# A change to a kernel

A Trainium2 kernel in raw Bass. Each change is traced through the code before it is run; then its result is given, and at the end why.

## The inputs

From the reference program:

~~~python
D_MODEL = 2048
BATCH = 1
SEQ = 256
DEPTH = 1
NSA_HEADS = 8
NSA_KV_HEADS = 2
NSA_GROUP = NSA_HEADS // NSA_KV_HEADS
HEAD_DIM = 128
NSA_DIM = NSA_HEADS * HEAD_DIM
NSA_KV_DIM = NSA_KV_HEADS * HEAD_DIM
CMP_BLOCK = 32
CMP_STRIDE = 16
SEL_BLOCK = 64
SEL_TOPK = 16
WINDOW = 512
WIN_Q_BLOCK = 128
SEL_Q_BLOCK = 64
ROPE_THETA = 10000.0
FORCE_SCORE = 1e9
DN_HEADS = 8
DN_HEAD_DIM = 128
DN_DIM = DN_HEADS * DN_HEAD_DIM
DN_CHUNK = 64
CONV_K = 4
D_FF = -(-(8 * D_MODEL) // (3 * 256)) * 256
NORM_EPS = 1e-6
NEG_INF = -1e30
IN_SPLITS = (NSA_DIM, 6 * NSA_KV_DIM, 3 * NSA_HEADS, 3 * DN_DIM, DN_DIM, DN_HEADS, DN_HEADS, 2 * D_MODEL)
N_IN = sum(IN_SPLITS)
D_MIX = D_MODEL
RWKV_HEAD = 64
RWKV_WIDTH = D_MIX // 2
RWKV_HEADS = RWKV_WIDTH // RWKV_HEAD
DECAY_LORA = 64
AAA_LORA = 64
GATE_LORA = 160
GN_EPS = 64e-5
QK_NOPE = 128
QK_ROPE = 64
V_HEAD = 128
MLA_WIDTH = D_MIX - RWKV_WIDTH
MLA_HEADS = MLA_WIDTH // V_HEAD
Q_LORA = 512
KV_LORA = 512
Q_BLOCK = 128
CONV_W = 3
def setup_inputs(seed=0):
    out = dict(first_inputs(seed))
    for name, value in second_inputs(seed + 1).items():
        if name != "x":
            out[name + "_2"] = value
    return out
def setup_inputs(seed=0):
    import zlib
    import numpy as np
    out = dict(_drawn_inputs(seed))
    spreads = {}
    factors = {'norm1_w': 3.36,
     'dn_norm_w': 6.308,
     'cmp_pe_k': 8.0,
     'cmp_pe_v': 8.0,
     'norm2_w': 3.164,
     'rwkv_w2_2': 30.72,
     'rwkv_k_k_2': 13.705,
     'rwkv_gn_w_2': 10.665,
     'rwkv_gn_b_2': 29.752,
     'mla_q_norm_g_2': 8.0,
     'mla_kv_norm_g_2': 5.349,
     'ffn_conv_b_2': 18.685,
     'rwkv_k_a_2': 2.95,
     'ffn_norm_g_2': 4.994}
    for name, (base, spread) in spreads.items():
        noise = np.random.default_rng([zlib.crc32(name.encode()), seed]).standard_normal(out[name].shape)
        drawn = base * np.exp(spread * noise) if base else spread * noise
        out[name] = jnp.asarray(drawn.astype(out[name].dtype))
    for name, factor in factors.items():
        out[name] = (out[name] * factor).astype(out[name].dtype)
    return out
~~~

## The kernel

This version passes the check below. Parts that the changes do not touch are left out, as marked.

~~~python
import itertools
from contextlib import ExitStack
import numpy as np
import concourse.bass as bass
from concourse import mybir
F32 = mybir.dt.float32
F32R = mybir.dt.float32r
I32 = mybir.dt.int32
ALU = mybir.AluOpType
ACT = mybir.ActivationFunctionType
AX = mybir.AxisListType
MUL, ADD, SUB, MAX = ALU.mult, ALU.add, ALU.subtract, ALU.max
# ... lines 13 to 15 left out
RING = 6
HIGH = 4
AHEAD = 3
# ... lines 19 to 82 left out
        self.sem, self.known, self.n, self.at = sem, known, 0, {}
    def inc(self, *name):
        self.n += 1
        if name:
            assert name not in self.at, name
            self.at[name] = self.n
        return 1
    def after(self, *name):
        return 1 if self.known is None else self.known[name]
# ... lines 92 to 140 left out
def plan(banks):
# ... lines 142 to 160 left out
    def dn(g, first=0, past=4):
        for n, base in enumerate((DQ0, DQ0 + 1024, DQ0 + 2048, DZ0)):
# ... lines 163 to 166 left out
    def kv(key, j):
# ... lines 168 to 181 left out
    kv("kc", 0)
    p.here("kc")
    kv("vc", 1)
    kv("ks", 2)
    kv("kw", 4)
    p.here("kw")
    rows("vs", (), "w_in", 16, list(range(KV0 + 768, KV0 + 1024)))
# ... lines 189 to 191 left out
    cmp("vc", "cmp_w1_v")
    p.here("cmpv")
    rows("vw", (), "w_in", 16, list(range(KV0 + 1280, KV0 + 1536)))
    p.here("vw")
# ... lines 196 to 229 left out
    last = list(range(RK0 + 256, RK0 + 288)) + [-1] * 32 + list(range(CQ0 + 1024, CQ0 + 1088))
    for j, cl in enumerate((C128(RK0), C128(RK0 + 128), last)):
# ... lines 232 to 272 left out
        before = self.freed.get(b)
# ... lines 274 to 295 left out
def arrange(main, sides):
# ... lines 297 to 299 left out
    queue = {(e, s): [(n, i) for n, (_, parts, _) in enumerate(steps) for i, (x, _) in enumerate(parts) if x.strip("+") == e]
# ... lines 301 to 307 left out
    def behind(parts, i):
        plain = [j for j, p in enumerate(parts) if p[0][0] != "+"]
        return [j for j, p in enumerate(parts)
# ... lines 311 to 363 left out
        start, last = behind(parts, i)
# ... lines 365 to 376 left out
def build(nc, known=None):
# ... lines 378 to 383 left out
    for i, u in enumerate(units):
# ... lines 385 to 387 left out
    order = {m: k for k, m in enumerate(split_)}
# ... lines 389 to 393 left out
    with ctx:
# ... lines 395 to 430 left out
        ps = [ctx.enter_context(nc.psum_tensor(f"ps{i}", [128, 512], F32)) for i in range(8)]
# ... lines 432 to 436 left out
        npe, nact, ndve = count("s_nsa_pe"), count("s_nsa_act"), count("s_nsa_dve")
# ... lines 438 to 473 left out
        vs, vw = ar.take(2, 256), ar.take(2, 256)
        kc = ar.take(32)
        vc = ar.take(2, 128)
# ... lines 477 to 513 left out
        ar.at = mark1 + 64 * SEQ
        tb = ar.take(4, SEQ)
        gp = ar.take(4, 258)
        cb = ar.take(4, SEQ)
        ub = ar.take(4, SEQ)
        ar.at = (ar.at + 31) // 16 * 16
        sqs, acc = ar.take(2, 512), ar.take(512)
        ar.at = mark1
        lw0 = ar.take(1024)
        lw12 = yT_[:, 8 * SEQ:16 * SEQ]
        lw = [lw0, lw12[:, 0:1024], lw12[:, 1024:2048]]
        cos_at = u_at + ar.at
        cos2, sin2 = ar.take(SEQ), ar.take(SEQ)
        lh = ar.take(4, SEQ)
        posi = sb("posi", SEQ, I32, at=u_at + ar.at)
        lat_at = u_at + ar.at
        cqT, ckvT, kpe = ar.take(4, SEQ), ar.take(4, SEQ), ar.take(2, SEQ)
        mxb2, smb2 = ar.take(2, 4), ar.take(2, 4)
        ws = []
        ws0 = ar.at
        raw_at = u_at + ar.at
        for _ in range(STREAMS):
            w = {}
            w["raw"] = [ar.take(3, 257) for _ in range(2)]
            a0 = ar.at
            w["LD"], w["C"], w["E"], w["KK"], w["A"], w["F"] = [ar.take(SEQ) for _ in range(6)]
            end = ar.at
            ar.at = a0
            w["X"], w["XT"], w["Y"] = [ar.take(4, 128) for _ in range(3)]
            assert ar.at == end
            w["rk"], w["g"], w["bon"] = [ar.take(SEQ) for _ in range(3)]
            lraw = shaped(U_[:, ar.at:ar.at + 771], 3, 257)
            w["AR"] = ar.take(2, 2, 128)
            w["B"], w["K"] = ar.take(SEQ), ar.take(SEQ)
            w["P1"], w["P2"] = ar.take(4, 256), ar.take(4, 256)
            w["Vp"] = ar.take(2, 2, 128)
            w["SAp"] = ar.take(2, 128)
            w["G"] = ar.take(128)
            w["Br"], w["Kr"] = ar.take(128), ar.take(128)
            w["S"] = ar.take(128)
            w["em"] = ar.take(4)
            ws.append(w)
        shift = ar.take(SEQ)
        y_high = [[yh_at[k // 8] + SEQ * (k % 8) for k in range(16)],
                  [raw_at + SEQ * k for k in range(2)] + [cos_at + SEQ * k for k in range(2)]
                  + [u_at + mark1 + SEQ * k for k in range(4)] + [lat_at + SEQ * k for k in range(8)]]
        qn, qp, kn = flat[:, 0:8, :], flat[:, 8:12, :], flat[:, 16:24, :]
        vm = shaped(hx_[:, 24 * SEQ:32 * SEQ], 2, 1024)
        rpt = flat[:, 12:14, :]
        Sm = [hx_[:, 12 * SEQ:16 * SEQ], ckvT.rearrange("p a b -> p (a b)")]
        PTm = [shaped(cqT[:, 2 * j:2 * j + 2, :].rearrange("p a b -> p (a b)"), 4, 128) for j in range(2)]
        def P(m):
            return m
        def need(key, *more):
            return [("data", index[key])] + list(more)
        sides = {"gates": [(n, x, need(("dn", 0, 0, 1))) for n, *x in GATES]}
        ready_ = [("gates", len(GATES))]
        names = [n for n, *_ in DELTA]
        sides["cv"] = [(f"conv{j}", [("DVE", 3.0)], need(("dn", g, j, 1), *ready_) + ([("dn", (g - 1) * len(names) + names.index("blk"))] if g else []))
                       for g in range(4) for j in range(3)]
        sides["dn"] = [(n, x, [("cv", 3 * g + 3)] if n == "tanh" else need(("dn", g, 3, 1)) if n == "z" else [])
                       for g in range(4) for n, *x in DELTA]
        sides["nsa"] = [(f"rq{g}", ROPE1, need(("q", 2 * g + 1), *ready_)) for g in range(4)] \
            + [("rkc", ROPE1, need(("kc", 1))), ("Bkc", [("DVE", 2.9)], []), ("rks", ROPE1, need(("ks", 1))), ("rkw", ROPE1, need(("kw", 1)))]
        for x in ("kc", "vc"):
            if x == "vc":
                sides["nsa"].append(("Bvc", [("DVE", 2.9)], need((x, 1))))
            sides["nsa"] += [("h" + x, [("PE", 0.2), ("DVE", 1.1)], need(("cmp" + x,))), ("t" + x, [("ACT", 1.0), ("DVE", 0.2)], []),
                             ("c" + x, [("PE", 0.4), ("ACT", 0.4)], [])]
        nsa_names = [n for n, _, _ in sides["nsa"]]
        turns_ = {}
        for name, first, count_, branches in (("nsa", [("nsa", len(sides["nsa"]))], 12, 3),
                                              ("mla", [("mla", 7)], 4, 1)):
            for s in range(2):
                sides[f"{name}{s}"] = []
            for t in range(count_):
                side, n = sides[f"{name}{t % 2}"], t // branches
                i, br = n % 2, t % branches
                small = name == "nsa" and br == 0
                last = (0.0, 0.0, (2.7, 4.4)[i])[br] if name == "nsa" else (0.9, 1.8)[i]
                for n_, *x in turn(16 if small else 128 * (i + 1), 1 if name == "nsa" else 2, last):
                    needs = list(first) if t < 2 and n_ == "s" else []
                    if name == "mla" and t == 1 and n_ == "s":
                        needs += need(("uv", 3))
                    if n_ == "t" and n:
                        needs.append(turns_[name, "o", n - 1])
                    if n_ == "o" and name == "nsa":
                        needs += [turns_[name, "t", t - 1], turns_[name, "t", t - 2]] + need(("vw",))
                    if n_ == "o" and name == "mla":
                        needs += need(("uv", 3)) + [(f"rw{r}", (8 // STREAMS - 1) * len(RECUR) + 1) for r in range(STREAMS)]
                    side.append((n_, x, needs))
                    turns_[name, "o" if n_ == "o" else "t", n if n_ == "o" else t] = (f"{name}{t % 2}", len(side))
        sides["lora"] = [("lora1", [("DVE", 3.2), ("ACT", 2.4)], need(("lora", 2))), ("lora2", [("DVE", 1.0)], [])]
        sides["trig"] = [("cast", [("DVE", 2.5)], need(("rw", 2, 0))), ("sin0", [("DVE", 1.5)], []), ("sin1", [("DVE", 1.5), ("ACT", 1.8)], []),
                         ("cos0", [("DVE", 1.1)], []), ("cos1", [("DVE", 1.9), ("ACT", 1.8)], [])]
        sides["xs"] = [("xs", [("DVE", 0.95)], need(("rw", 7, 2))) for _ in range(8)]
        sides["mx"] = [("mix", [("POOL", 2.8)], need(("rw", q, j))) for q in range(8) for j in range(3)]
        for s in range(STREAMS):
            of = {"lw": [("lora", 2)], "fin": [("mla", 4)]}
            sides[f"rw{s}"] = [(n, x, [("mx", 3 * q + 3)] if n == "dec" else of.get(n, []) if n != "fin" or q >= 4 else [])
                               for q in range(s, 8, STREAMS) for n, *x in RECUR]
        lat = [("lsq", [("DVE", 1.2)]), ("lat", [("PE", 1.8), ("ACT", 1.7), ("DVE", 3.8)])]
        sides["mla"] = [(n, x, need(("lat", 7))) for n, x in lat + lat] \
            + [("rq0", ROPE, need(("uq", 11))), ("rq1", ROPE, []), ("rk", [("PE", 0.5), ("DVE", 2.1)], need(("uk", 7)))]
        taken = [n for n, *_ in RECUR].index("rows") + 1
        needs = {units[index[("cmpkc",)]].first(): [("nsa", nsa_names.index("Bkc") + 1)],
                 units[index[("cmpvc",)]].first(): [("nsa", nsa_names.index("Bvc") + 1)],
                 units[index[("q", 7)]].first(): [("gates", 1)],
                 mark["uq"]: [("mla", 4)]}
        halves_at = {}
        for x, block_, t, of in (("up0", 0, 0, turns_["nsa", "o", 3]), ("up1", 0, 8, ("dn", len(sides["dn"]))),
                                 ("out1", 1, 8, turns_["mla", "o", 3])):
            for j in range(4):
                halves_at[mark[x] - 4 + j] = [(block_, t + 2 * j, [of])]
        for x, t, of in (("uv", 0, [("rw0", 2 * len(RECUR) + taken), ("rw1", len(RECUR))]),
                         ("uv", 2, [("rw0", 2 * len(RECUR)), ("rw1", 2 * len(RECUR)), ("mla", 7)]),
                         ("out1", 4, [(f"rw{s}", 3 * len(RECUR) + 1) for s in range(STREAMS)]),
                         ("out1", 6, [(f"rw{s}", 4 * len(RECUR)) for s in range(STREAMS)])):
            halves_at.setdefault(mark[x] + {0: 0, 2: 1, 4: -1, 6: 0}[t], []).append((1, t, of))
        halved = {mark[x]: (mark[x] - 1, 0) for x in ("up0", "up1", "out1")}
        halved[mark["out0"]] = mark["uv"] + 1, 0
        halved[mark["out1"] + 1] = mark["out1"], 2
        for g in range(2, 4):
            needs[units[index[("dn", g, 0, 0)]].first()] = [("cv", 3 * (g - 2) + 3)]
            needs[units[index[("dn", g, 3, 0)]].first()] = [("dn", (g - 2) * len(names) + names.index("z") + 1)]
        for q in range(2 * STREAMS, 8):
            needs[units[index[("rw", q, 0)]].first()] = [(f"rw{q % STREAMS}", (q // STREAMS - 2) * len(RECUR) + taken)]
        def one_half(u):
            return u.kind in ("cmpkc", "cmpvc", "vs", "vw", "uv", "uq", "uk")
        def sums_x(u):
            return u.kind in ("wo", "down", "wout")
        work = {"PE": [], "ACT": [], "DVE": [], "POOL": []}
        last = {}
        before = {}
        for u in units:
            before[u.i] = last.get(u.bank)
            last[u.bank] = u.i
        for m, (name, _, kt, cl) in enumerate(blocks):
            if len(cl) == 128 and name not in WHOLE or name.startswith("cmp"):
                cost = [TILE33 if name in WHOLE else TILE] * kt
            elif len(cl) == 256 and kt == 4 and mark["uq"] <= m and not mark["uv"] <= m < mark["out0"]:
                cost = [TILE4 if name in WHOLE else TILE] * 8
            else:
                cost = [(2 * TILE4 if name in WHOLE else ROWS) * kt]
            starts, ends = p.starts.get(m, []), p.ends.get(m, [])
            for k, c in enumerate(cost):
                first = [u for u in starts if u.parts[0][3] // 128 * kt == k or len(cost) == 1]
                of = [("lo", m)] if k == 0 and m in order and m >= AHEAD else []
                of += [("parts", halved[m][0])] if m in halved and k == halved[m][1] else []
                of += (needs.get(m, []) if k == 0 else []) + [("free", before[u.i]) for u in first if before[u.i] is not None]
                gives = [("used", m)] if k == len(cost) - 1 else []
                gives += [("end", u.i) for u in ends if k == len(cost) - 1 or len(ends) == 2 and u is ends[0] and k == kt - 1]
                work["PE"].append((m + k / len(cost), c, of, gives))
        for m in range(M + 3):
            ends = p.ends.get(m - 1, [])
            own = [u for u in ends if not sums_x(u)]
            both_ = [u for u in ends if not one_half(u)]
            later = [u.kind for u in p.ends.get(m - 2, [])]
            work["ACT"].append((m - 0.5, 0.4 * len(own) + 0.4 * (later.count("mg") + later.count("up")), [("end", u.i) for u in own] + [("data", u.i) for u in p.ends.get(m - 2, []) if u.kind == "mg"],
# ... lines 673 to 681 left out
            of = [("used", x - RING)] if split_too and x >= RING else []
            of += [("used", split_[order[x] - HIGH])] if split_too and order[x] >= HIGH else []
            work["ACT"].append((m, 1.06 * n + hold, of + [k for h in halves_at.get(m, []) for k in h[2]], [("hi", x)]))
# ... lines 685 to 708 left out
        def place_of(u):
# ... lines 710 to 723 left out
            if u.kind in ("q", "kc", "vc", "ks", "kw"):
                return {"q": qT, "kc": kcT, "vc": vcT, "ks": ksT, "kw": kwT}[u.kind][:, key[0], :]
# ... lines 726 to 733 left out
        def normed(u):
            return u.kind in ("gates", "dn", "q", "kc", "vc", "ks", "kw", "mg", "gate", "fup", "lora", "rw", "lat")
# ... lines 736 to 743 left out
        def _(e):
            def mm(out, l, r, start, stop):
                return e.matmul(out, l, r, start=start, stop=stop)
# ... lines 747 to 799 left out
            def main():
                e.wait_ge(s_c0, 16)
                last = {}
                for u in units:
# ... lines 804 to 806 left out
                    for n, (m, k0, kt, off) in enumerate(u.parts):
# ... lines 808 to 824 left out
                        if u.kind in ("vs", "vw", "uv"):
# ... lines 826 to 840 left out
                        else:
                            for k in range(kt):
# ... lines 843 to 854 left out
                                if u.kind == "wout":
                                    for n_, half in enumerate(moving(u, k0 + k)):
# ... lines 857 to 862 left out
                        if off + 128 >= nc_ or u.kind in ("vs", "vw", "uv"):
# ... lines 864 to 982 left out
                    e.wait_ge(dpool.sem, dpool.after("kg", g))
                    for h in range(2):
                        i = mm(ps[b][:, 128 * h:128 * h + 128], Kg[:, h, :], Sd[:, h, :], True, True)
                    i.then_inc(dpe.sem, dpe.inc("kgs", g))
                    yield "kgs"
                    b = take(dact, "vn1", g)
                    e.wait_ge(ddve.sem, ddve.after("rr1", g))
                    for h in range(2):
                        i = mm(ps[b][:, 128 * h:128 * h + 128], DT[:, 2 * h + 1, :], Rr[:, h, :], True, True)
                    i.then_inc(dpe.sem, dpe.inc("r1", g))
                    yield "r1"
                    b = take(dact, "oc", g)
                    e.wait_ge(dact.sem, dact.after("vn1", g))
                    for m in range(4):
                        o = ps[b][:, 128 * m:128 * m + 128]
                        if m % 2:
                            mm(o, Sd[:, m // 2, :], qd[:, m // 2, :], True, False)
                        i = mm(o, VN[:, m, :], At[:, m, :], m % 2 == 0, True)
                    i.then_inc(dpe.sem, dpe.inc("o", g))
                    yield "o"
                    b = take(dact, "ro", g)
                    e.wait_ge(dpool.sem, dpool.after("sq", g))
                    mm(ps[b][:, :], ones, tm[:, 2:4, :].rearrange("p a b -> p (a b)"), True, True)\
                        .then_inc(dpe.sem, dpe.inc("on", g))
                    yield "on"
            def nsa_first():
                take = turns(Rota([3]))
                def compress(key, w2, is_k):
                    b = take(ndve, "x", key)
                    e.wait_ge(mact.sem, mact.after("free", index[("cmp" + key,)]))
                    e.transpose(ps[b][:, 0:33], hidT[0:33, :], ident[0:33, 0:33]).then_inc(npe.sem, npe.inc("x", key))
                    yield "h" + key
                    b = take(nact, "c", key)
                    e.wait_ge(ndve.sem, ndve.after("u", key))
                    if is_k:
                        mm(ps[b][:, 0:32], C(w2), hid2[:, 0:32], True, True).then_inc(npe.sem, npe.inc("c", key))
                    else:
                        for h in range(2):
                            i = mm(ps[b][0:16, 128 * h:128 * h + 128], hid2[:, 16 * h:16 * h + 16], C(w2), True, True)
                        i.then_inc(npe.sem, npe.inc("c", key))
                    yield "c" + key
                e.wait_ge(gact.sem, gact.after("kdf"))
                yield from compress("kc", "w2k", True)
                yield from compress("vc", "w2v", False)
            def nsa(s):
                take = turns(Rota([3 + s]))
                S_ = Sb[s]
                for turn in range(s, 12, 2):
                    n, br = turn // 3, turn % 3
                    kv, i = n // 2, n % 2
                    q = [qT[:, 4 * kv + h, 128 * i:128 * i + 128] for h in range(4)]
                    kT, nk = (None, ksT, kwT)[br], (16, 128 * (i + 1), 128 * (i + 1))[br]
                    S = shaped(S_[:, 0:4 * nk], 4, nk)
                    if turn == s:
                        e.wait_ge(nact.sem, nact.after("c", "vc"))
                        e.wait_ge(ndve.sem, ndve.after("rope2", "kw"))
                        e.wait_ge(ndve.sem, ndve.after("u", "vc"))
                    per = 4 if br == 0 else 512 // nk
                    for a in range(0, 4, per):
                        b = take(ndve, "s", turn, a)
                        for h in range(a, a + per):
                            k_ = kc[:, 16 * kv:16 * kv + 16] if br == 0 else kT[:, kv, 0:nk]
                            t = mm(ps[b][:, nk * (h - a):nk * (h - a) + nk], q[h], k_, True, True)
                        t.then_inc(npe.sem, npe.inc("s", turn, a))
                        yield "s"
                    for j in range(1 if br == 0 else i + 1):
                        w = min(nk, 128)
                        b = take(nact, "pt", turn, j)
                        e.wait_ge(ndve.sem, ndve.after("p", turn))
                        for h in range(4):
                            t = tr(ps[b][0:w, 128 * h:128 * h + 128], S[:, h, w * j:w * j + w])
                        t.then_inc(npe.sem, npe.inc("t", turn, j))
                        yield "t"
                    if br == 2:
                        b = take(nact, "o", n)
                        if n < 2:
                            e.wait_ge(mact.sem, mact.after("free", index[("vw",)]))
                        pt = [(3 * n, 0)] + [(3 * n + x, j) for x in (1, 2) for j in range(i + 1)]
                        for h in range(4):
                            for m, (of, j) in enumerate(pt):
                                if h == 0:
                                    e.wait_ge(nact.sem, nact.after("pt", of, j))
                                v = (vs, vw)[of % 3 - 1][:, j, 128 * kv:128 * kv + 128] if m else vc[0:16, kv, :]
                                p_ = PT[m][:, h, :] if m else PT[0][0:16, h, :]
                                t = mm(ps[b][:, 128 * h:128 * h + 128], v, p_, m == 0, m == len(pt) - 1)
                        t.then_inc(npe.sem, npe.inc("o", n))
                        yield "o"
            def rwkv(s):
                w = ws[s]
                pc, ac, vc_, qc = rpe[s], ract[s], rdve[s], rpool[s]
                take = turns(Rota([3 + 2 * s, 4 + 2 * s]))
                AR, Bt, Kt = w["AR"], w["B"], w["K"]
                P1, P2, Vp, SAp, G, Br, Kr, S = [w[n] for n in ("P1", "P2", "Vp", "SAp", "G", "Br", "Kr", "S")]
                X, XT, Y = w["X"], w["XT"], w["Y"]
                E, F, yc = w["E"], w["rk"], w["X"].rearrange("p a b -> p (a b)")[:, 0:256]
                sq = w["X"].rearrange("p a b -> p (a b)")[:, 256:512]
                for q in range(s, 8, STREAMS):
                    pcs = slice(128 * q, 128 * q + 128)
                    v = raw_of(q)[:, 2, 1:257]
                    b = take(vc_, "A", q)
                    if q == s:
                        e.wait_ge(ldve.sem, ldve.after("lora"))
                        e.wait_ge(s_lw, 32)
                    mm(ps[b][:, 0:256], lw[0][:, pcs], lh[:, 0, :], True, True)
                    mm(ps[b][:, 256:512], lw[0][:, pcs], lh[:, 3, :], True, True).then_inc(pc.sem, pc.inc("lw", q))
                    b = take(ac, "g", q)
                    mm(ps[b][:, 0:256], lw[1][:, pcs], lh[:, 1, :], True, False)
                    mm(ps[b][:, 0:256], lw[2][:, pcs], lh[:, 2, :], False, True).then_inc(pc.sem, pc.inc("lg", q))
                    yield "lw"
                    b = take(vc_, "kk2", q)
                    e.wait_ge(ac.sem, ac.after("kk", q))
                    mm(ps[b][:, 0:256], bones, E, True, True).then_inc(pc.sem, pc.inc("kk", q))
                    yield "kk"
                    b = take(vc_, "bon", q)
                    e.wait_ge(qc.sem, qc.after("rk", q))
                    mm(ps[b][:, 0:256], bones, F, True, True).then_inc(pc.sem, pc.inc("rk", q))
                    yield "rk"
                    b = take(ac, "kr", q)
                    e.wait_ge(vc_.sem, vc_.after("ab", q))
                    tr(ps[b][:, 0:128], v[:, 0:128])
                    tr(ps[b][:, 128:256], v[:, 128:256])
                    mm(ps[b][:, 256:384], Bt[:, 0:128], ident, True, True)
                    mm(ps[b][:, 384:512], Kt[:, 0:128], ident, True, True).then_inc(pc.sem, pc.inc("rows", q))
                    yield "rows"
                    for x, src in ((1, Bt), (2, Kt)):
                        bs = [take(vc_, "p", x, h, q) for h in range(2)]
                        for c in range(2):
                            for h in range(2):
                                hr_ = slice(64 * h, 64 * h + 64)
                                t = mm(ps[bs[h]][:, 256 * c:256 * c + 256], src[hr_, 128 * c:128 * c + 128],
                                       AR[hr_, c, :, :].rearrange("p a b -> p (a b)"), True, True)
                        t.then_inc(pc.sem, pc.inc("p", x, q))
                        yield f"p{x}"
                    yield from invert(pc, vc_, take, X, XT, P1[:, :, 0:128], Y, q)
                    e.wait_ge(vc_.sem, vc_.after("x", 6, q))
                    e.wait_ge(ac.sem, ac.after("kr", q))
                    for c in range(2):
                        b = take(ac, "G", c, q)
                        if c == 1:
                            e.wait_ge(vc_.sem, vc_.after("S", q))
                            mm(ps[b][:, 0:128], AR[:, 1, 0, :], S, True, False)
                        for h in range(2):
                            hc = slice(64 * h, 64 * h + 64)
                            t = mm(ps[b][:, hc], P2[:, 2 * h + c, 0:128], Vp[:, c, h, hc], c == 0, c == 0 or h == 1)
                        t.then_inc(pc.sem, pc.inc("G", c, q))
                        yield f"G{c}"
                        b = take(ac, "sa", c, q)
                        e.wait_ge(ac.sem, ac.after("G", c, q))
                        for h in range(2):
                            hc = slice(64 * h, 64 * h + 64)
                            t = mm(ps[b][:, hc], XT[:, 2 * h + c, :], G[:, hc], True, True)
                        t.then_inc(pc.sem, pc.inc("sa", c, q))
                        yield f"sa{c}"
                        b = take(ac, "yc", c, q)
                        e.wait_ge(ac.sem, ac.after("sa", c, q))
                        o = ps[b][:, 0:128]
                        if c == 1:
                            mm(o, S, AR[:, 1, 1, :], True, False)
                        for h in range(2):
                            mm(o, SAp[:, h, :], P1[:, 2 * h + c, 128:256], c == 0 and h == 0, False)
                            t = mm(o, Vp[:, c, h, :], P2[:, 2 * h + c, 128:256], False, h == 1)
                        t.then_inc(pc.sem, pc.inc("o", c, q))
                        if c == 0:
# ... lines 1146 to 1178 left out
            def mla(s):
                take = turns(Rota([(7, 2)[s]]))
                for n in range(s, 4, 2):
# ... lines 1182 to 1197 left out
                    for j in range(i + 1):
                        b = take(aact, "pt", n, j)
# ... lines 1200 to 1207 left out
                    for h in range(4):
                        for j in range(i + 1):
                            if h == 0:
                                e.wait_ge(aact.sem, aact.after("pt", n, j))
# ... lines 1212 to 1215 left out
            weave(main(), [Side(n, places["PE"][n], g) for n, g in (
                ("gates", gates()), ("dn", deltanet()), ("nsa", nsa_first()), ("nsa0", nsa(0)), ("nsa1", nsa(1)),
                ("rw0", rwkv(0)), ("rw1", rwkv(1)), ("mla", mla_first()), ("mla0", mla(0)), ("mla1", mla(1)))])
        @block.scalar
        def _(e):
# ... lines 1221 to 1239 left out
            def high_of_y(block_, t):
                if block_ == 0:
                    c, name = (nact, ("o", 3)) if t < 8 else (ddve, ("y", 3))
# ... lines 1243 to 1256 left out
            def evac0(u):
# ... lines 1258 to 1264 left out
                if u.kind in ("vs", "vw"):
                    e.wait_ge(gact.sem, gact.after("rcol"))
                    for i in range(2):
                        c = copy((vs if u.kind == "vs" else vw)[:, i, :], ps[u.bank][:, SEQ * i:SEQ * i + SEQ], scale=rcol[:, i:i + 1])
# ... lines 1269 to 1289 left out
                elif u.kind == "mg":
# ... lines 1291 to 1293 left out
                    elif t == 2:
                        e.wait_ge(nact.sem, nact.after("o", 3))
# ... lines 1296 to 1357 left out
            def main():
                e.wait_ge(s_c0, 16)
                copy(sg[1][:, 0:1], C("eps")).then_inc(mact.sem, mact.inc())
                for i, (a, n) in enumerate(FIRST):
# ... lines 1362 to 1494 left out
            def nsa_first():
                def compress(key, is_k):
                    e.wait_ge(ndve.sem, ndve.after("g", key))
                    e.activation(hid2[:, 0:32], hid2[:, 0:32], ACT.Tanh, scale=0.7978845608028654)\
                        .then_inc(nact.sem, nact.inc("g", key))
                    yield "t" + key
                    e.wait_ge(npe.sem, npe.after("c", key))
                    if is_k:
                        copy(kc, ps[3][:, 0:32], scale=0.5).then_inc(nact.sem, nact.inc("c", key))
                    else:
                        copy(vc[0:16, :, :], shaped(ps[3][0:16, 0:256], 2, 128), scale=0.5)\
                            .then_inc(nact.sem, nact.inc("c", key))
                    yield "c" + key
                yield from compress("kc", True)
                yield from compress("vc", False)
            def nsa(s):
                for turn in range(s, 12, 2):
                    n, br = turn // 3, turn % 3
                    kv, i = n // 2, n % 2
                    nk = (16, 128 * (i + 1), 128 * (i + 1))[br]
                    S = shaped(Sb[s][:, 0:4 * nk], 4, nk)
                    e.wait_ge(ndve.sem, ndve.after("d", turn))
                    e.activation(S, S, ACT.Exp).then_inc(nact.sem, nact.inc("e", turn))
                    yield "sm1"
                    for j in range(1 if br == 0 else i + 1):
# ... lines 1520 to 1523 left out
                        copy(PT[(br and 1 + (br - 1) * (i + 1) + j)][0:w, :, :], shaped(ps[3 + s][0:w, :], 4, 128))\
                            .then_inc(nact.sem, nact.inc("pt", turn, j))
                        yield "t"
                    if br == 2:
                        e.wait_ge(npe.sem, npe.after("o", n))
                        copy(yT[:, 4 * kv:4 * kv + 4, 128 * i:128 * i + 128], shaped(ps[3 + s][:, :], 4, 128))\
                            .then_inc(nact.sem, nact.inc("o", n))
# ... lines 1531 to 1543 left out
            def rwkv(s):
                w = ws[s]
                pc, ac, vc_, qc = rpe[s], ract[s], rdve[s], rpool[s]
# ... lines 1547 to 1551 left out
                for q in range(s, 8, STREAMS):
# ... lines 1553 to 1558 left out
                    if q > s:
                        e.wait_ge(qc.sem, qc.after("y", q - STREAMS))
# ... lines 1561 to 1582 left out
                    copy(Br, ps[b][:, 256:384]).then_inc(ac.sem, ac.inc("br", q))
# ... lines 1584 to 1622 left out
            def mla(s):
                bank = (7, 2)[s]
                for n in range(s, 4, 2):
# ... lines 1626 to 1631 left out
                    for j in range(i + 1):
# ... lines 1633 to 1635 left out
                        copy(PTm[j], shaped(ps[bank][:, :], 4, 128)).then_inc(aact.sem, aact.inc("pt", n, j))
# ... lines 1637 to 1644 left out
            weave(main(), [Side(n, places["ACT"][n], g) for n, g in (
                ("gates", gates()), ("dn", deltanet()), ("nsa", nsa_first()), ("nsa0", nsa(0)), ("nsa1", nsa(1)),
                ("lora", lora()), ("trig", trig()), ("rw0", rwkv(0)), ("rw1", rwkv(1)), ("mla", mla_first()), ("mla0", mla(0)), ("mla1", mla(1)))])
        @block.vector
        def _(e):
            def tt(out, a, b, op):
                return e.tensor_tensor(out, a, b, op)
# ... lines 1652 to 1969 left out
            def nsa_first():
# ... lines 1971 to 1979 left out
                def window(src, key, pe):
                    if key == "vc":
                        e.wait_ge(mact.sem, mact.after("free", index[("cmpkc",)]))
                        e.wait_ge(mpool.sem, mpool.after("sc", index[("vc", 1)]))
# ... lines 1984 to 1991 left out
                def hidden(key):
                    x, u = hid[:, 0:32], hid2[:, 0:32]
                    e.wait_ge(npe.sem, npe.after("x", key))
                    if key == "vc":
# ... lines 1996 to 2007 left out
                    e.wait_ge(nact.sem, nact.after("g", key))
# ... lines 2009 to 2022 left out
                window(vcT, "vc", "pe_v")
                yield "Bvc"
                yield from hidden("vc")
            def nsa(s):
# ... lines 2027 to 2032 left out
                def shares(S, nk, mult, turn):
                    e.wait_ge(nact.sem, nact.after("e", turn))
# ... lines 2035 to 2041 left out
                for turn in range(s, 12, 2):
                    n, br = turn // 3, turn % 3
                    kv, i = n // 2, n % 2
                    gt = gate[:, i, :].rearrange("p (h b) -> p h b", b=3)[:, 4 * kv:4 * kv + 4, br]
                    nk = (16, 128 * (i + 1), 128 * (i + 1))[br]
                    S = shaped(Sb[s][:, 0:4 * nk], 4, nk)
                    per = 4 if br == 0 else 512 // nk
                    if br == 0:
# ... lines 2050 to 2052 left out
                    if turn == 0:
                        e.wait_ge(nact.sem, nact.after("c", "vc"))
# ... lines 2055 to 2116 left out
            def rwkv(s):
                w = ws[s]
                pc, ac, vc_, qc = rpe[s], ract[s], rdve[s], rpool[s]
                rota = Rota([3 + 2 * s, 4 + 2 * s])
                bon = w["bon"]
# ... lines 2122 to 2126 left out
                for q in range(s, 8, STREAMS):
# ... lines 2128 to 2160 left out
                    e.wait_ge(qc.sem, qc.after("ka", q))
# ... lines 2162 to 2172 left out
                    if q > s:
                        e.wait_ge(qc.sem, qc.after("y", q - STREAMS))
                    tt(bon, ps[b][:, 0:256], v, MUL).then_inc(vc_.sem, vc_.inc("bon", q))
                    yield "rk"
                    e.wait_ge(qc.sem, qc.after("k", q))
# ... lines 2178 to 2276 left out
            weave(main(), [Side(n, places["DVE"][n], g) for n, g in (
                ("gates", gates()), ("cv", convs()), ("dn", deltanet()), ("nsa", nsa_first()), ("nsa0", nsa(0)), ("nsa1", nsa(1)),
                ("lora", lora()), ("trig", trig()), ("xs", scaled()), ("rw0", rwkv(0)), ("rw1", rwkv(1)), ("mla", mla_first()), ("mla0", mla(0)), ("mla1", mla(1)))])
        @block.gpsimd
        def _(e):
            def tt(out, a, b, op):
                return e.tensor_tensor(out, a, b, op)
# ... lines 2284 to 2301 left out
                e.memset(raw[0][:, :, 0:3], 0.0).then_inc(dpool.sem, dpool.inc())
                e.memset(raw[1][:, :, 0:3], 0.0).then_inc(dpool.sem, dpool.inc("pads"))
                for j in range(1, 7):
                    e.wait_ge(mact.sem, mact.after("sq", "norm1", 2 * j + 1))
                    if j > 1:
                        e.wait_ge(mpool.sem, mpool.last())
                    tt(acc, sqs[:, 0, :] if j == 1 else acc, sqs[:, j % 2, :], ADD)\
                        .then_inc(mpool.sem, mpool.inc("acc", "norm1", 2 * j + 2))
                for m in range(M + 1):
                    yield m - 0.5
                    for u in p.ends.get(m - 1, []):
                        evac0(u)
                        if SUMS.get(u.i) == "attn_g":
                            for w in ws:
                                for r in w["raw"]:
                                    e.memset(r[:, :, 0:1], 0.0).then_inc(mpool.sem, mpool.inc())
                                e.memset(w["Vp"], 0.0).then_inc(mpool.sem, mpool.inc())
                                e.memset(w["SAp"], 0.0).then_inc(mpool.sem, mpool.inc())
                            mpool.also("pads2")
                    yield m
                    if m == mark["main2"]:
                        e.wait_ge(used.sem, used.after(m - 1))
                        e.memset(lraw[:, :, 0:1], 0.0).then_inc(mpool.sem, mpool.inc("pads"))
                    if m == mark["ffn2"]:
                        e.wait_ge(used.sem, used.after(m - 1))
                        e.memset(gp[:, :, 0:2], 0.0).then_inc(mpool.sem, mpool.inc("gp"))
            def deltanet():
                e.wait_ge(s_cst, 16)
                for g in range(4):
                    e.wait_ge(dact.sem, dact.after("eg", g))
                    e.wait_ge(ddve.sem, ddve.after("cv", g))
                    for h in range(2):
                        m = 2 * h + 1
                        tt(Kg[:, h, :], cv[:, 2 + h, 128:256], EG[:, m, :], MUL).then_inc(dpool.sem, dpool.inc())
                        i = tt(qd[:, h, :], cv[:, h, 128:256], EG[:, m, :], MUL)
                        i.then_inc(dpool.sem, dpool.inc("kg", g) if h else dpool.inc())
                    yield "lt"
                    e.wait_ge(dact.sem, dact.after("oc", g))
                    tt(tm[:, 2:4, :], tm[:, 0:2, :], tm[:, 0:2, :], MUL).then_inc(dpool.sem, dpool.inc("sq", g))
                    yield "o"
            def mix():
                for q in range(8):
                    a = raw_of(q)
                    for j in range(3):
                        e.wait_ge(mpool.sem, mpool.after("sc", index[("rw", q, j)]))
                        if q or j:
                            e.wait_ge(xpool.sem, xpool.last())
                        tt(shift, a[:, j, 0:256], a[:, j, 1:257], SUB).then_inc(xpool.sem, xpool.inc())
                        e.wait_ge(xpool.sem, xpool.last())
                        e.tensor_scalar(shift, shift, C("mu", 8 * j + q, 8 * j + q + 1), None, MUL).then_inc(xpool.sem, xpool.inc())
                        e.wait_ge(xpool.sem, xpool.last())
                        i = tt(a[:, j, 1:257], a[:, j, 1:257], shift, ADD)
                        i.then_inc(xpool.sem, xpool.inc("mix", q) if j == 2 else xpool.inc())
                        yield "mix"
            def rwkv(s):
                w = ws[s]
                qc, vc_ = rpool[s], rdve[s]
                A, f, bon, G_ = w["A"], w["rk"], w["bon"], w["g"]
                for q in range(s, 8, STREAMS):
                    def V1(name):
                        return C(name, q, q + 1)
                    r, k, _ = [raw_of(q)[:, j, 1:257] for j in range(3)]
                    if q > s:
                        e.wait_ge(rpe[s].sem, rpe[s].after("rk", q - STREAMS))
                    e.wait_ge(vc_.sem, vc_.after("a", q))
                    e.tensor_scalar(f, A, 1.0, V1("k_a"), SUB, MUL).then_inc(qc.sem, qc.inc("ka", q))
                    e.wait_ge(qc.sem, qc.last())
                    tt(f, f, k, MUL).then_inc(qc.sem, qc.inc())
                    e.wait_ge(qc.sem, qc.last())
                    tt(k, k, f, ADD).then_inc(qc.sem, qc.inc("k", q))
                    e.wait_ge(qc.sem, qc.last())
                    tt(f, r, k, MUL).then_inc(qc.sem, qc.inc())
                    e.wait_ge(qc.sem, qc.last())
                    e.tensor_scalar(f, f, V1("r_k"), None, MUL).then_inc(qc.sem, qc.inc("rk", q))
                    yield "dec"
                    y = yT[:, q, :]
                    e.wait_ge(vc_.sem, vc_.after("yr", q))
                    e.tensor_scalar(y, y, V1("gn_w"), V1("gn_b"), MUL, ADD).then_inc(qc.sem, qc.inc())
                    e.wait_ge(qc.sem, qc.last())
                    tt(y, y, bon, ADD).then_inc(qc.sem, qc.inc())
                    e.wait_ge(qc.sem, qc.last())
                    e.wait_ge(ract[s].sem, ract[s].after("g", q))
                    tt(y, y, G_, MUL).then_inc(qc.sem, qc.inc("y", q))
                    yield "fin"
            weave(main(), [Side(n, places["POOL"][n], g) for n, g in (
                ("dn", deltanet()), ("mx", mix()), ("rw0", rwkv(0)), ("rw1", rwkv(1)))])
        @block.sync
        def _(e):
            def load(m):
                if m >= M:
                    return
                n = blocks[m][2] * len(blocks[m][3])
                slot = (m % RING) * BLK
                if m >= RING:
                    e.wait_ge(used.sem, used.after(m - RING))
                e.dma_start(ring[:, slot:slot + n], d_w[offs[m]:offs[m] + 128 * n].rearrange("(p n) -> p n", p=128))\
                    .then_inc(s_ring[m % RING], 16)
            e.dma_start(cst[:, 0:NC0], d_cst[:, 0:NC0]).then_inc(s_c0, 16)
            for i, (t, n) in enumerate(FIRST):
                c = slice(SEQ * t, SEQ * (t + n))
                e.dma_start(xT_[:, c], d_x[:, c]).then_inc(s_x[i], 16)
                if i < 4:
                    load(i)
            e.dma_start(cst[:, NC0:NC], d_cst[:, NC0:NC]).then_inc(s_cst, 16)
            for m in range(4, M):
                if m == mark["main2"] + RING - 1:
                    e.wait_ge(used.sem, used.after(mark["main2"] - 1))
                    e.dma_start(posi[:, :], d_pos).then_inc(s_pos, 16)
                    e.dma_start(lw0, d_lora[:, 0:1024]).then_inc(s_lw, 16)
                    e.dma_start(lw12, d_lora[:, 1024:3072]).then_inc(s_lw, 16)
                load(m)
            for t, n in ((0, 4), (4, 4), (8, 4), (12, 2), (14, 2)):
                e.wait_ge(mdve.sem, mdve.after("o", t + n - 2))
                e.dma_start(d_out[:, SEQ * t:SEQ * (t + n)], hx_[:, SEQ * t:SEQ * (t + n)]).then_inc(s_out, 16)
            e.wait_ge(s_out, 80)
    return blocks, {name: c.at for name, c in counts.items()}, total
def constants(inp):
    cols, n = layout()
    out = np.zeros((128, n), np.float32)
    def put(name, a):
        at, w = cols[name]
        assert a.shape == (128, w), (name, a.shape)
        out[:, at:at + w] = a
    def chan(v):
        return np.asarray(v).reshape(-1, 128).T
    i = np.arange(128)
    I, J = i[:, None], i[None, :]
    put("ident", np.eye(128, dtype=np.float32))
    put("ones", np.ones((128, 128), np.float32))
    put("bones", (I // 64 == J // 64).astype(np.float32))
    put("utri", (I <= J).astype(np.float32))
    put("SU", (I < J).astype(np.float32))
    put("head", np.stack([i < 64, i >= 64], 1).astype(np.float32))
    K = np.arange(64)[None, :]
    put("MC", np.concatenate([I // 2 ** l == 2 * (K // 2 ** l) + 1 for l in range(3, 7)], 1).astype(np.float32))
    put("B8", (I // 8 == J // 8).astype(np.float32))
    put("E8", (I % 8 == np.arange(8)[None, :]).astype(np.float32))
    put("causal", np.where(J <= I, 0, NEG).astype(np.float32))
    put("causalT", np.where(J >= I, 0, NEG).astype(np.float32))
    R2 = np.zeros((128, 128), np.float32)
    for b in (0, 64):
        for j in range(32):
            R2[b + j + 32, b + j] = -1
            R2[b + j, b + j + 32] = 1
    put("R2", R2)
    inv1 = (1.0 / (10000.0 ** (np.arange(0, 128, 2) / 128))).astype(np.float32)
    ang = np.arange(SEQ, dtype=np.float32)[None, :] * inv1[i % 64][:, None]
    put("cos1", np.cos(ang))
    put("sin1", np.roll(np.sin(ang) * np.where(np.arange(128) < 64, -1, 1)[:, None], 64, 0))
    put("inv2", (10000.0 ** (-(i % 32) / 32)).astype(np.float32)[:, None])
    c = np.arange(16)
    cm = [np.where((c[None, :] * 16 + 31 <= (128 * t + i)[:, None]) & (c[None, :] < 15), 0, NEG) for t in range(2)]
    put("cmpmask", np.concatenate(cm, 1).astype(np.float32))
    put("anyv", np.stack([i >= 31, i >= 0], 1).astype(np.float32))
    put("eps", np.full((128, 1), EPS, np.float32))
    put("eps128", np.full((128, 1), 128 * EPS, np.float32))
    put("eps64", np.full((128, 1), 64e-5, np.float32))
    for name, key in (("norm1", "norm1_w"), ("norm2", "norm2_w"), ("normf", "norm_f_w"), ("attn_g", "attn_norm_g_2"),
                      ("ffn_g", "ffn_norm_g_2"), ("final_g", "final_norm_g_2"), ("w0", "rwkv_w0_2"),
# ... lines 2461 to 2509 left out
~~~

## The check

Each version is built for the chip and then run in the instruction-level simulator with its race detector on. The run must end, and the outputs must be finite and agree with the reference within bounds. A version can fail by a data race, a semaphore race, a deadlock, NaN or inf, wrong values, a read of memory that it has not written, or a refusal by the build. The simulator fills memory that was never written with NaN and refuses most reads of bytes that still belong to an earlier tile.

## Change 1, to the kernel above

~~~diff
--- before.py
+++ after.py
@@ -2378,7 +2378,7 @@
                     e.wait_ge(vc_.sem, vc_.after("yr", q))
                     e.tensor_scalar(y, y, V1("gn_w"), V1("gn_b"), MUL, ADD).then_inc(qc.sem, qc.inc())
                     e.wait_ge(qc.sem, qc.last())
-                    tt(y, y, bon, ADD).then_inc(qc.sem, qc.inc())
+                    tt(y, y, bon, ALU.pow).then_inc(qc.sem, qc.inc())
                     e.wait_ge(qc.sem, qc.last())
                     e.wait_ge(ract[s].sem, ract[s].after("g", q))
                     tt(y, y, G_, MUL).then_inc(qc.sem, qc.inc("y", q))
~~~

### Trace

1. The diff has one hunk, in the GpSimd `rwkv(s)` generator: `tt(y, y, bon, ADD)` becomes `tt(y, y, bon, ALU.pow)`. It touches `y = yT[:, q, :]` (input and output), `bon = w["bon"]` (second input) and the increment `qc.inc()` on `rpool[s].sem`. No tile, shape, index, PSUM bank or wait is added, removed or moved.

2. Semaphores. The instruction still carries `.then_inc(qc.sem, qc.inc())`, is preceded by `e.wait_ge(qc.sem, qc.last())` and followed by another. Per trip `qc` counts "ka", one unnamed, "k", one unnamed, "rk", the gn scale, this instruction and "y": 8 increments. Counting from the first trip of a stream, this instruction raises the count to 7, on the second trip to 15, on the third to 23, and on the fourth (q = 6 or 7, with two streams `rw0`, `rw1`) to 31. These numbers are the same before and after, so every waiter meets the same increment.

3. Ordering of `y`. The writer just before is `e.tensor_scalar(y, y, V1("gn_w"), V1("gn_b"), MUL, ADD).then_inc(...)`, and the wait on `qc.last()` holds the changed instruction until that completes. The next reader, `tt(y, y, G_, MUL)`, waits on `qc.last()` again. Both sides are fenced by completion increments.

4. Ordering of `bon`. Can the next trip overwrite it early? The vector engine writes `tt(bon, ps[b][:, 0:256], v, MUL)` only after `e.wait_ge(qc.sem, qc.after("y", q - STREAMS))` when `q > s`. "y" is incremented by the instruction after the changed one, which closes the write-after-read. For the read-after-write, GpSimd waits on `vc_.after("yr", q)`; the line that increments "yr" is left out. The address and timing of the read are untouched by the diff.

5. Operand legality. `tt` here is `e.tensor_tensor(out, a, b, op)` on GpSimd. `bon` is `ar.take(SEQ)`, 256 columns of the SBUF arena; `y` is a slice of `yT`, which this engine already writes. No PSUM operand appears, so the rule in the Trainium skill, "GPSIMD Engine Reference", that this engine cannot reach PSUM is not engaged.

6. Is `pow` accepted as the op of a GpSimd `tensor_tensor`? The Trainium skill does not say. The printed code uses only MUL, ADD, SUB and MAX by name from `ALU`. A refusal at build time is possible, but no printed line establishes it; this question stays open and the trace goes on to the values.

7. The base. `y` before the scale comes from the vector engine's "yr" step (left out); the names `gn_w`, `gn_b`, `eps64` = 64e-5 and `GN_EPS` mark it as a group norm over a 64-channel head. A group norm subtracts the mean, so roughly half of each head's values are negative. The inputs multiply `rwkv_gn_w_2` by 10.665 and `rwkv_gn_b_2` by 29.752. The unscaled draws are not printed, but for any channel the value is w·z + b with z of both signs over 256 positions. To stay positive in all 1024 channels, b would have to exceed several times |w| everywhere, about 30 or more for a weight drawn near one. Over 128 × 256 = 32768 elements per trip, many negative bases are to be expected.

8. The exponent. `bon` is `ps[b][:, 0:256]` times `v`, where the PSUM holds `mm(ps[b][:, 0:256], bones, F, True, True)`, the per-head sum of r·k·r_k. It is a product of float data, of both signs, and practically never an integer.

9. The result. A negative base raised to a non-integer power has no real value: (-5.2) to the power 0.37 is NaN in floating point. A second route exists for positive bases: 10 to the power 40, or a base near zero with a large negative exponent, overflows fp32 to inf. The first route needs no special magnitude and occurs on the first trip, q = 0 or q = 1.

10. Propagation. `tt(y, y, G_, MUL)` keeps NaN. `yT[:, q, :]` is then split into halves for the "out1" blocks, which depend on the `rw{s}` steps, and contracted in the `wout` matmuls, so one NaN channel spoils every output feature of that position. The later norm and feed-forward carry it to `hx_` and `d_out`. Nothing printed clamps or masks it.

11. Weighing. Races, semaphore faults, deadlock and unwritten reads are excluded by steps 2 to 4, since only the op code changed. A build refusal of `pow` on GpSimd would come earliest, but rests on unknown builder behaviour. What the printed lines show is NaN from negative bases on every schedule, which ranks above merely wrong finite values. The forecast is a failure by NaN at the first changed instruction, with refusal as the runner-up.

Verdict before the run: it produces NaN or inf (chance of passing: 2 in 100).

### Result

The version produced NaN or inf.

~~~text
NonfiniteError: yT_56 has 16529 nan elements, 50.4425048828125%
~~~

## Why change 1 failed

Another version passed the same check. Against the failing version:

~~~diff
--- before.py
+++ after.py
@@ -590,7 +590,7 @@
                 side, n = sides[f"{name}{t % 2}"], t // branches
                 i, br = n % 2, t % branches
                 small = name == "nsa" and br == 0
-                last = (0.0, 0.0, (2.7, 4.4)[i])[br] if name == "nsa" else (0.9, 1.8)[i]
+                last = (0.0, 0.0, (3.1, 4.9)[i])[br] if name == "nsa" else (0.9, 1.8)[i]
                 for n_, *x in turn(16 if small else 128 * (i + 1), 1 if name == "nsa" else 2, last):
                     needs = list(first) if t < 2 and n_ == "s" else []
                     if name == "mla" and t == 1 and n_ == "s":
@@ -1058,13 +1058,12 @@
                         if n < 2:
                             e.wait_ge(mact.sem, mact.after("free", index[("vw",)]))
                         pt = [(3 * n, 0)] + [(3 * n + x, j) for x in (1, 2) for j in range(i + 1)]
-                        for h in range(4):
-                            for m, (of, j) in enumerate(pt):
-                                if h == 0:
-                                    e.wait_ge(nact.sem, nact.after("pt", of, j))
-                                v = (vs, vw)[of % 3 - 1][:, j, 128 * kv:128 * kv + 128] if m else vc[0:16, kv, :]
+                        for m, (of, j) in enumerate(pt):
+                            e.wait_ge(nact.sem, nact.after("pt", of, j))
+                            v = (vs, vw)[of % 3 - 1][:, j, 128 * kv:128 * kv + 128] if m else vc[0:16, kv, :]
+                            for h in range(4):
                                 p_ = PT[m][:, h, :] if m else PT[0][0:16, h, :]
-                                t = mm(ps[b][:, 128 * h:128 * h + 128], v, p_, m == 0, m == len(pt) - 1)
+                                t = mm(ps[b][:, 128 * h:128 * h + 128], v, p_, m == 0 and h == 0, m == len(pt) - 1 and h == 3)
                         t.then_inc(npe.sem, npe.inc("o", n))
                         yield "o"
             def rwkv(s):
@@ -2378,7 +2377,7 @@
                     e.wait_ge(vc_.sem, vc_.after("yr", q))
                     e.tensor_scalar(y, y, V1("gn_w"), V1("gn_b"), MUL, ADD).then_inc(qc.sem, qc.inc())
                     e.wait_ge(qc.sem, qc.last())
-                    tt(y, y, bon, ALU.pow).then_inc(qc.sem, qc.inc())
+                    tt(y, y, bon, ADD).then_inc(qc.sem, qc.inc())
                     e.wait_ge(qc.sem, qc.last())
                     e.wait_ge(ract[s].sem, ract[s].after("g", q))
                     tt(y, y, G_, MUL).then_inc(qc.sem, qc.inc("y", q))
~~~

The changed GpSimd line `tt(y, y, bon, ALU.pow)` raises `y` to the power `bon` where the passing kernel adds them. The deciding rule is floating-point arithmetic on the code's values, not a skill page: a negative base with a non-integer exponent has no real value.

`y = yT[:, q, :]` has just been scaled by `gn_w` and shifted by `gn_b`, and a normalised value takes both signs. `bon` is a matmul sum times `v`, so it is practically never an integer.

The message fits this. 16529 / 0.504425 = 32768 = 128 × 256, the size of one `y` slice, and 16529 is 145 above half of it, which fits about half the bases being negative. The message names only `yT_56`; it is likely this instruction's output on a stream's first trip.

The passing version restores `tt(y, y, bon, ADD)`. Its other two hunks change a pair of numbers in the `nsa` schedule and the loop order of the `nsa` "o" matmuls; they are not needed for the repair, because the kernel above passes without them. That cures the fault, since a sum of these finite values stays finite and is the intended term.

A chip would be harmed too, because the code computes a power in place of a sum. What GpSimd on a chip returns for a negative base is not run.

The trace in hindsight. Step 10 is wrong in one detail: of q = 0 to 7, `halves_at` places only t = 4 and 6 (q = 4 to 7) by the "out1" mark, at `mark["out1"] - 1` and `mark["out1"]`, while t = 0 and 2 (q = 0 to 3, the first trips included) sit at `mark["uv"]` and `mark["uv"] + 1`, and `halved[mark["out0"]]` points to the latter. Steps 7 to 9 decided it: bases of both signs, non-integer exponents. Step 7's 32768 elements match the message's total, and "roughly half" matches 50.44%. Step 2's counts 7, 15, 23, 31 recount correctly for two streams.

The result settles step 6: the build accepted `ALU.pow` on GpSimd. Step 7 inferred the group norm from names, with the "yr" lines left out. Step 4's read-after-write of `bon` and step 10's path through `wout` also rested on left-out lines. The message reports NaN in `yT_56`, so it does not confirm step 10's spread to `d_out`. Step 9's "first trip" is likely, but the message does not name it.

To carry over. When a change swaps only the ALU op of an elementwise instruction, test the new op's domain against the sign and range of each operand. A power whose base comes from a mean-subtracted norm and whose exponent is float data gave NaN in about half the elements in the simulator.
